# A change to a kernel

A Trainium2 kernel in raw Bass. Each change is traced through the code before it is run; then its result is given, and at the end why.

## The inputs

From the reference program:

~~~python
D_MODEL = 1024
BATCH = 1
SEQ = 256
DEPTH = 2
DEC_BATCH = 8
DEC_SEQ = 4
PAST_LEN = 2048
PAGE_SIZE = 128
N_A_LAYERS = DEPTH // 2
N_B_LAYERS = DEPTH - N_A_LAYERS
N_DENSE = (DEPTH + 1) // 2
N_MOE = DEPTH // 2
CONV_CH = D_MODEL
CONV_W = 31
HEAD_DIM = 64
N_HEADS = D_MODEL // HEAD_DIM
N_KV_HEADS = 4
GROUP = N_HEADS // N_KV_HEADS
WINDOW = 128
BLOCK = WINDOW
NUM_BUCKETS = 32
MAX_DISTANCE = 128
D_FF = 2816
N_EXPERTS = 8
TOP_K = 2
D_FF_EXPERT = 3584
EPS = 1e-6
kernel_name = 'yoco_conformer_swa_sink_moe_step'
_drawn_inputs = setup_inputs
def setup_inputs(seed: int = 0) -> dict:
    key = jax.random.key(seed)
    ks = iter(jax.random.split(key, 40))
    def nrm(shape, scale):
        return jax.random.normal(next(ks), shape, jnp.float32) * scale
    def gain(shape):
        return 1.0 + nrm(shape, 0.02)
    HD = N_HEADS * HEAD_DIM
    return {
        'x_prompt': nrm((BATCH, SEQ, D_MODEL), 1.0),
        'x_sample': nrm((DEC_BATCH, DEC_SEQ, D_MODEL), 1.0),
        'state_conv': nrm((N_A_LAYERS, DEC_BATCH, CONV_W - 1, CONV_CH), 0.5),
        'cache_k_win': nrm((DEC_BATCH, WINDOW, N_KV_HEADS, HEAD_DIM), 1.0),
        'cache_v_win': nrm((DEC_BATCH, WINDOW, N_KV_HEADS, HEAD_DIM), 1.0),
        'g_conv_norm': gain((N_A_LAYERS, D_MODEL)),
        'w_pw1': nrm((N_A_LAYERS, D_MODEL, 2 * CONV_CH), D_MODEL ** -0.5),
        'b_pw1': nrm((N_A_LAYERS, 2 * CONV_CH), 0.02),
        'w_dw': nrm((N_A_LAYERS, CONV_W, CONV_CH), CONV_W ** -0.5),
        'b_dw': nrm((N_A_LAYERS, CONV_CH), 0.02),
        'g_ln': gain((N_A_LAYERS, CONV_CH)),
        'b_ln': nrm((N_A_LAYERS, CONV_CH), 0.02),
        'w_pw2': nrm((N_A_LAYERS, CONV_CH, D_MODEL), CONV_CH ** -0.5),
        'b_pw2': nrm((N_A_LAYERS, D_MODEL), 0.02),
        'g_kv_norm': gain((D_MODEL,)),
        'w_kv': nrm((D_MODEL, 2 * N_KV_HEADS * HEAD_DIM), D_MODEL ** -0.5),
        'g_k_norm': gain((HEAD_DIM,)),
        'g_attn_norm': gain((N_B_LAYERS, D_MODEL)),
        'w_q': nrm((N_B_LAYERS, D_MODEL, HD), D_MODEL ** -0.5),
        'g_q_norm': gain((N_B_LAYERS, HEAD_DIM)),
        'sinks': nrm((N_B_LAYERS, N_HEADS), 1.0),
        'w_o': nrm((N_B_LAYERS, HD, D_MODEL), HD ** -0.5),
        'rel_bias': nrm((NUM_BUCKETS, N_HEADS), 0.5),
        'g_ffn_norm': gain((N_DENSE, D_MODEL)),
        'w_gate': nrm((N_DENSE, D_MODEL, D_FF), D_MODEL ** -0.5),
        'w_up': nrm((N_DENSE, D_MODEL, D_FF), D_MODEL ** -0.5),
        'w_down': nrm((N_DENSE, D_FF, D_MODEL), D_FF ** -0.5),
        'g_moe_norm': gain((N_MOE, D_MODEL)),
        'w_router': nrm((N_MOE, D_MODEL, N_EXPERTS), D_MODEL ** -0.5),
        'w_e_gate': nrm((N_MOE, N_EXPERTS, D_MODEL, D_FF_EXPERT), D_MODEL ** -0.5),
        'w_e_up': nrm((N_MOE, N_EXPERTS, D_MODEL, D_FF_EXPERT), D_MODEL ** -0.5),
        'w_e_down': nrm((N_MOE, N_EXPERTS, D_FF_EXPERT, D_MODEL), D_FF_EXPERT ** -0.5),
    }
def setup_inputs(seed=0):
    import zlib
    import numpy as np
    out = dict(_drawn_inputs(seed))
    spreads = {}
    factors = {'g_kv_norm': 8.09,
     'g_attn_norm': 27.073,
     'g_q_norm': 35.761,
     'sinks': 18.446,
     'g_ffn_norm': 3.633,
     'b_ln': 2.754,
     'g_moe_norm': 8.0}
    for name, (base, spread) in spreads.items():
        noise = np.random.default_rng([zlib.crc32(name.encode()), seed]).standard_normal(out[name].shape)
        drawn = base * np.exp(spread * noise) if base else spread * noise
        out[name] = __import__('jax').numpy.asarray(drawn.astype(out[name].dtype))
    for name, factor in factors.items():
        out[name] = (out[name] * factor).astype(out[name].dtype)
    return out
~~~

## The kernel

This version passes the check below. Parts that the changes do not touch are left out, as marked.

~~~python
from contextlib import ExitStack
import numpy as np
import concourse.bass as bass
from concourse import mybir
F32 = mybir.dt.float32
F32R = mybir.dt.float32r
I32 = mybir.dt.int32
ALU = mybir.AluOpType
ACT = mybir.ActivationFunctionType
AX = mybir.AxisListType
P = 128
D = 1024
KT_D = D // P
SEQ, NB, DS = 256, 8, 4
NS = NB * DS
T = SEQ + NS
TT = [(0, 128), (128, 128), (256, NS)]
CW = 31
HD, NH, NKV, GR = 64, 16, 4, 4
WIN = 128
FF, FE, NE, TOP_K = 2816, 3584, 8, 2
FT = FF // P
FH = FT // 2
EPS = 1e-6
MASKED = -1e30
UNIT = 2048
BPU = UNIT // P
CH = 256
NCH = FE // CH
UPE = 3 * NCH
LAND, RING = 6, 4
RAW = 4
SLOTS = 128
PASSES = -(-T // SLOTS)
TURN_AT = 3
SCATTER_AT = KT_D + 2
NOT_HERE = 4096.0
DVE_CHANNELS = [0, 2, 4, 6]
PE_CHANNELS = [1, 3, 5, 7]
CONV_BEHIND = {3: 0, 5: 1, 7: 2}
TAPS_BEHIND = [9, 3, 3, 33, 3, 33, 3]
TAPS = 8
GROUPS = [range(a, min(a + TAPS, CW)) for a in range(0, CW, TAPS)]
DOWN_UNITS = -(-KT_D * FH // BPU)
U_PW1 = 0
U_PW2 = U_PW1 + KT_D
U_GU = [U_PW2 + KT_D // 2, 0]
U_DOWN = [U_GU[0] + FH, 0]
U_GU[1] = U_DOWN[0] + DOWN_UNITS
U_DOWN[1] = U_GU[1] + FH
U_K = U_DOWN[1] + DOWN_UNITS
U_V = U_K + 1
U_Q = U_V + 1
U_O = U_Q + KT_D // 2
DENSE = U_O + KT_D // 2
DOWN_LAST = KT_D * FH - BPU * (DOWN_UNITS - 1)
VEC = {}
# ... lines 58 to 63 left out
NVEC = _at
CON = {}
# ... lines 66 to 70 left out
NCON = _at
NREL = 33
RLEN = 384
def build(nc, io):
    with ExitStack() as ctx:
        def sb(name, shape, dt=F32, stack=ctx):
            return stack.enter_context(nc.sbuf_tensor(name, shape, dt))
        def sem(name):
            return ctx.enter_context(nc.semaphore(name))
        bank = [ctx.enter_context(nc.psum_tensor(f"bank{i}", [P, 512], F32)) for i in range(8)]
        STAT, MEAN = bank[7], bank[6]
# ... lines 82 to 84 left out
        X = sb("X", [P, KT_D, T])
# ... lines 86 to 93 left out
        def phase(*tensors):
            phases[0] += 1
            with ExitStack() as stack:
                return [sb(f"{n}_{phases[0]}", s, dt, stack) for n, s, dt in tensors]
# ... lines 98 to 113 left out
        bias, S, pT, SS, bias_o = phase(
            *attn, ("bias", [P, 2, GR, 2 * P], F32), ("S", [P, 2, GR * 2 * P], F32),
            ("pT", [P, 2, 512], F32), ("SS", [P, 4, WIN + NS], F32), ("bias_o", [P, 4, NB, DS], F32))[8:]
        raw_flat = raw[:].rearrange("p a t -> p (a t)")
        QZ = raw_flat[:, 0:16 * 64].rearrange("p (n b r) -> p n b r", n=2, b=NB)
# ... lines 119 to 123 left out
        moe = [("d_hi0", [P, UNIT], F32R), ("d_hi1", [P, UNIT], F32R),
               ("d_lo0", [P, UNIT], F32R), ("d_lo1", [P, UNIT], F32R),
               ("oe_hi", [SLOTS, D], F32R), ("oe_lo", [SLOTS, D], F32R), ("pick", [P, 3, SLOTS], F32),
               ("PT", [SLOTS, T], F32R), ("tok", [P, 3, 2], F32), ("slot_row", [SLOTS, 1], I32),
               ("slot_gate", [SLOTS, 1], F32), ("next_gate", [SLOTS, 1], F32), ("slot_of", [P, 3, PASSES * NE + 1], F32),
               ("gate_of", [P, 3, PASSES * NE + 1], F32), ("lg", [P, 6, 3, NE], F32), ("rt", [P, 3], F32),
               ("cmp", [P, 2, 3, NE, NE], F32), ("top", [P, 16], F32), ("trips", [1, 2], I32)]
        (d_hi0, d_hi1, d_lo0, d_lo1, oe_hi, oe_lo, pick, PT, tok, slot_row, slot_gate, next_gate, slot_of, gate_of, lg, rt,
         cmp_, top, trips, xe_hi, xe_lo, xt, silu_g, he, heT_hi, heT_lo) = phase(
            *moe, ("xe_hi", [P, D], F32R), ("xe_lo", [P, D], F32R), ("xt", [SLOTS, D], F32),
            ("silu_g", [P, CH], F32), ("he", [SLOTS, CH], F32), ("heT_hi", [P, CH], F32R), ("heT_lo", [P, CH], F32R))
        Hm, H_tok, zero_row = phase(*moe, ("Hm", [P, KT_D, T], F32), ("H_tok", [P, 3, D], F32),
                                    ("zero_row", [1, D], F32))[-3:]
        d_hi, d_lo = [d_hi0, d_hi1], [d_lo0, d_lo1]
        def v(name, k=0, n=1):
            a = VEC[name][0] + k
            return vec[:, a:a + n]
        def c(name):
            return con[:, CON[name][0]:CON[name][1]]
# ... lines 143 to 179 left out
        wo_done, x_attn = sem("wo_done"), sem("x_attn")
        hm_ready, lg_done, lg_ready, htok_done, htok_ready, ex_ready, sel_ready, pos_done, route_ready = (
            sem(n) for n in ("hm_ready", "lg_done", "lg_ready", "htok_done", "htok_ready", "ex_ready",
                             "sel_ready", "pos_done", "route_ready"))
        h_stored, rt_inverse, htok_scaled, rows_placed, rows_ready, gates_ready, xt_ready, oe_hi_ready, zero_made, pick_zero, zero_stored, rows_seen, gate_kept = (
            sem(n) for n in ("h_stored", "rt_inverse", "htok_scaled", "rows_placed", "rows_ready", "gates_ready",
                             "xt_ready", "oe_hi_ready", "zero_made", "pick_zero",
                             "zero_stored", "rows_seen", "gate_kept"))
        P_ready, gathered, xe_hi_ready, xe_ready, PT_done, PT_ready = (
            sem(n) for n in ("P_ready", "gathered", "xe_hi_ready", "xe_ready", "PT_done", "PT_ready"))
        esilu_ready, he_ready, heT_done, heT_hi_ready, heT_ready = (
            sem(n) for n in ("esilu_ready", "he_ready", "heT_done", "heT_hi_ready", "heT_ready"))
# ... lines 192 to 194 left out
        STEPS = [(0, 0), (0, 1), (1, 0), (1, 1), None, (2, 0), (2, 1), (3, 0), (3, 1)]
        TURNS = [0]
# ... lines 197 to 199 left out
        OUT_STEPS = [i for i, _step in enumerate(STEPS) if _step is None or _step[0] % 2 == 1]
        FIRST_UNITS = [(0, 0), (0, 1), (1, 0), (1, 1)]
        def sample_out(rows, ng, i):
            return bank[6][rows, 256 * ng:256 * ng + 256].rearrange("p (b i g t) -> p i g b t", b=NB, i=2, g=GR)[:, i]
        def sample_rows(dst, rows, ng):
            return dst[rows, GR * ng:GR * ng + GR, SEQ:T].rearrange("p g (b t) -> p g b t", b=NB)
        def h_number(a, k):
            return KT_D * a + k if a < 3 else 3 * KT_D + 2 * k + (a - 3)
        def toeplitz(head, n_heads, rows, first, cols):
            per_head = P * RLEN
            return bass.AP(tensor=io["rel_rows"].tensor, offset=head * per_head + first,
                           ap=[[RLEN - 1, rows], [per_head, n_heads], [1, cols]])
        h_rows = nc.dram_tensor("h_rows", [T + 1, D], F32, kind="Internal").ap()
# ... lines 213 to 252 left out
        def _(pe):
            def mm3(out, w, x, start, stop):
                pe.matmul(out, w[0], x[0], start=start, stop=False)
                pe.matmul(out, w[0], x[1], start=False, stop=False)
                return pe.matmul(out, w[1], x[0], start=False, stop=stop)
            def wblock(n, i):
                a, b = i * P, (i + 1) * P
                return w_hi[n % RING][:, a:b], w_lo[n % RING][:, a:b]
            def H(k, a=0, b=T):
                return H_hi[:, k, a:b], H_lo[:, k, a:b]
            def G(k):
                return G_hi[:, k, :], G_lo[:, k, :]
            def wait_h(a, k):
                m = h_number(a, k)
                pe.wait_ge(h_ready[m % 2], m // 2 + 1)
            def mean_part(q, k):
                pe.wait_ge(sq_ready, KT_D * q + k + 1)
                pe.matmul(STAT[:, 0:T], c("mean_d"), sq[:, k % 2, :], start=(k == 0),
                          stop=(k == KT_D - 1)).then_inc(sq_summed, 1)
# ... lines 272 to 274 left out
            def conv(m):
# ... lines 276 to 279 left out
                pe.wait_ge(u_ready, PE_CHANNELS[m] + 1)
                for g, taps in enumerate(GROUPS):
                    pe.wait_ge(diag_ready, CW * m + taps[-1] + 1)
                    for w in taps:
# ... lines 284 to 378 left out
            def head_mean(i):
                pe.wait_ge(kq_sq, i + 1)
                if i >= 2:
                    pe.wait_ge(kq_sd, i - 1)
                pe.matmul(bank[4 + i % 2][:, 0:T], c("mean_head"), sq[:, i % 2, :], start=True,
                          stop=True).then_inc(kq_ms, 1)
            pe.wait_ge(split, U_V + 1)
            for i, (t0, nt) in enumerate(TT):
                for k in range(KT_D):
                    a = k * 256
                    last = mm3(bank[2 + i // 2][0:nt, 256 * (i % 2):256 * (i % 2) + 256],
                               H(k, t0, t0 + nt), (w_hi[U_V % RING][:, a:a + 256], w_lo[U_V % RING][:, a:a + 256]),
                               k == 0, k == KT_D - 1)
                if i < 2:
# ... lines 393 to 396 left out
            pe.wait_ge(rr_ready, 4)
            for i, (t0, nt) in enumerate(TT):
                last = pe.matmul(bank[6][0:nt, i:i + 1], rr[:, t0:t0 + nt], c("mean_head")[:, 0:1], start=True, stop=True)
            last.then_inc(rt_done, 1)
            for t in range(KT_D):
# ... lines 402 to 496 left out
            def route_sums(k):
                pe.wait_ge(sq_ready, KT_D * 4 + k + 1)
                pe.wait_ge(hm_ready, k + 1)
                if k == 0:
                    pe.wait_ge(pick_zero, 1)
                    pe.matmul(STAT[:, 0:32], ident, pick[:, 0, 0:32], start=True, stop=False)
                for i, (t0, nt) in enumerate(TT):
                    last = pe.matmul(STAT[0:nt, i:i + 1], sq[:, k % 2, t0:t0 + nt], c("mean_d")[:, 0:1],
                                     start=False, stop=False)
                last.then_inc(sq_summed, 1)
                for i, (t0, nt) in enumerate(TT):
                    last = pe.matmul(STAT[0:nt, 8 + NE * i:8 + NE * i + NE], Hm[:, k, t0:t0 + nt], router[:, k, :],
                                     start=False, stop=False)
                if k == KT_D - 1:
                    pe.matmul(STAT[:, 0:32], ident, pick[:, 0, 0:32], start=False, stop=True).then_inc(lg_done, 1)
            def to_tokens(k):
                if k >= 4:
                    pe.wait_ge(htok_ready, 3)
                for i, (t0, nt) in enumerate(TT):
                    last = pe.transpose(bank[4 + i][0:nt, P * (k % 4):P * (k % 4) + P], Hm[:, k, t0:t0 + nt], ident)
                if k % 4 == 3:
                    last.then_inc(htok_done, 1)
            pe.wait_ge(o_ready, len(OUT_STEPS))
            for d in range(KT_D):
                n = U_O + d // 2
                pe.wait_ge(split, n + 1)
                if d >= 4:
                    pe.wait_ge(x_attn, d - 3)
                for k in range(KT_D):
                    last = mm3(bank[d % 4][:, 0:T], wblock(n, KT_D * (d % 2) + k), H(k), k == 0, k == KT_D - 1)
                last.then_inc(wo_done, 1)
                if d % 2:
                    pe.wait_ge(wo_done, d + 1)
                    pe.sem_inc(used, 1)
                if d >= 2:
                    route_sums(d - 2)
                    to_tokens(d - 2)
            pe.wait_ge(kv_stored, 80)
            pe.sem_inc(d_used, 2)
            for k in (KT_D - 2, KT_D - 1):
                route_sums(k)
            for k in (KT_D - 2, KT_D - 1):
                to_tokens(k)
            sel = lg[:, 1]
            pe.wait_ge(sel_ready, 1)
            for i, (t0, nt) in enumerate(TT):
                for j in range(i + 1):
                    m = TT[j][1]
                    pe.matmul(STAT[0:nt, 32 + NE * i:32 + NE * i + NE], (c("before") if j == i else c("ones"))[0:m, 0:nt],
                              sel[0:m, j, :], start=(j == 0), stop=(j == i))
            for j in range(3):
                m = TT[j][1]
                last = pe.matmul(STAT[:, 64:64 + NE], c("ones")[0:m, :], sel[0:m, j, :], start=(j == 0), stop=(j == 2))
            last.then_inc(pos_done, 1)
            def gather(trip, h):
                pe.wait_ge(xt_ready, 16 * (trip + 1))
                for k in range(4):
                    last = pe.transpose(bank[4 + h][:, P * k:P * k + P], xt[:, (4 * h + k) * P:(4 * h + k + 1) * P], ident)
                last.then_inc(gathered, 1)
            def slot_rows(out):
                for j, (t0, nt) in enumerate(TT):
                    last = pe.matmul(out[:, 0:2], pick[0:nt, j, :], tok[0:nt, j, :],
                                     start=(j == 0), stop=(j == 2))
                last.then_inc(rows_placed, 1)
            def turn_picks():
                for j, (t0, nt) in enumerate(TT):
                    last = pe.transpose(bank[4][:, t0:t0 + nt], pick[0:nt, j, :], ident[0:nt, 0:nt])
                last.then_inc(PT_done, 1)
            pe.wait_ge(P_ready, 1)
            slot_rows(bank[0])
            pe.wait_ge(htok_ready, 6)
            gather(0, 0)
            gather(0, 1)
            pe.wait_ge(route_ready, 1)
            n_trips = pe.value_load(trips[0:1, 1:2], min_val=NE, max_val=PASSES * NE)
            def back(trip, k, out=bank[7], banks=1):
                pe.wait_ge(oe_ready, trip * 2 + 2)
                pe.wait_ge(PT_ready, trip + 1)
                if k >= banks:
                    pe.wait_ge(y_added, trip * KT_D + (k - banks + 1))
                if banks == 1 and k == 0:
                    pe.wait_ge(gates_ready, trip + 1)
                pe.matmul(out[:, 0:T], oe_hi[:, P * k:P * k + P], PT[:, :], start=True, stop=False)
                pe.matmul(out[:, 0:T], oe_lo[:, P * k:P * k + P], PT[:, :], start=False, stop=True).then_inc(y_done, 1)
            def gate_up(trip, ch, h):
                n = DENSE + 2 * ch + h
                pe.wait_ge(split, trip * (2 * NCH) + n + 1)
                for k in range(4):
                    kk = 4 * h + k
                    last = mm3(bank[ch % 2][:, :], (xe_hi[:, kk * P:kk * P + P], xe_lo[:, kk * P:kk * P + P]),
                               (w_hi[n % RING][:, 512 * k:512 * k + 512], w_lo[n % RING][:, 512 * k:512 * k + 512]),
                               kk == 0, kk == KT_D - 1)
                last.then_inc(used, 1)
            pe.wait_ge(xe_ready, 1)
            gate_up(0, 0, 0)
            pe.wait_ge(xe_ready, 2)
            gate_up(0, 0, 1)
            with pe.Fori(0, n_trips) as trip:
                def turn(ch):
                    pe.wait_ge(he_ready, trip * NCH + ch + 1)
                    for k in range(2):
                        last = pe.transpose(bank[6][:, P * k:P * k + P], he[:, P * k:P * k + P], ident)
                    last.then_inc(heT_done, 1)
                def down(ch):
                    pe.wait_ge(heT_ready, trip * NCH + ch + 1)
                    if ch == 0:
                        pe.wait_ge(oe_ready, trip * 2 + 2)
                    pe.wait_ge(d_split, trip * NCH + ch + 1 + 2)
                    for h in range(2):
                        for k in range(2):
                            a = D * k + 512 * h
                            last = mm3(bank[2 + h][:, :], (heT_hi[:, P * k:P * k + P], heT_lo[:, P * k:P * k + P]),
                                       (d_hi[ch % 2][:, a:a + 512], d_lo[ch % 2][:, a:a + 512]),
                                       ch == 0 and k == 0, ch == NCH - 1 and k == 1)
                    last.then_inc(d_used, 1)
                for ch in range(NCH):
                    if ch + 1 < NCH:
                        gate_up(trip, ch + 1, 0)
                        turn(ch)
                        gate_up(trip, ch + 1, 1)
# ... lines 617 to 627 left out
                    if ch == SCATTER_AT + 1:
                        with pe.If(trip < n_trips - 1):
                            pe.wait_ge(PT_ready, trip + 2)
                            gather(trip + 1, 0)
                            gather(trip + 1, 1)
                    if ch == TURN_AT:
                        turn_picks()
                    if ch == TURN_AT + 3:
                        with pe.If(trip < n_trips - 1):
                            pe.wait_ge(P_ready, trip + 2)
                            slot_rows(bank[5])
            for k in range(KT_D):
                back(n_trips, k, bank[4 + k % 4], 4)
        @block.scalar
        def _(act):
# ... lines 643 to 645 left out
            def hi_to(m):
                nonlocal n_hi
                while n_hi < min(m, DENSE):
                    n = n_hi
                    act.wait_ge(landed[n % LAND], 16 * (n // LAND + 1))
                    if n >= RING:
                        act.wait_ge(used, n - RING + 1)
                    cols = DOWN_LAST * P if n in (U_DOWN[0] + DOWN_UNITS - 1, U_DOWN[1] + DOWN_UNITS - 1) else UNIT
                    act.copy(w_hi[n % RING][:, 0:cols], land[n % LAND][:, 0:cols]).then_inc(hi_done, 1)
                    n_hi += 1
            def square(q, src, k):
                if KT_D * q + k >= 2:
                    act.wait_ge(sq_summed, KT_D * q + k - 1)
                act.activation(sq[:, k % 2, :], src[:, k, :], ACT.Square).then_inc(sq_ready, 1)
            def root(q):
                act.wait_ge(sq_summed, KT_D * (q + 1))
                act.activation(sd[:], STAT[:, 0:T], ACT.Sqrt, bias=c("eps")).then_inc(sd_ready, 1)
            def h_hi(a, k, dst):
                m = h_number(a, k)
                act.wait_ge(raw_ready, m + 1)
                act.copy(dst[:, k, :], raw[:, m % RAW, :]).then_inc(h_hi_ready, 1)
# ... lines 667 to 675 left out
            def diagonals(m, g):
                if m >= 1:
                    act.wait_ge(diag_used, len(GROUPS) * (m - 1) + g + 1)
                for w in GROUPS[g]:
                    act.activation(diag[:, g, w - GROUPS[g][0], :], ident, ACT.Identity,
                                   scale=w_dw[:, PE_CHANNELS[m], w:w + 1]).then_inc(diag_ready, 1)
            def conv_out(m):
                act.wait_ge(cv_done, m + 1)
                act.activation(C[:, PE_CHANNELS[m], 0:SEQ], bank[4 + m % 2][:, 0:SEQ], ACT.Identity,
                               bias=v("b_dw", PE_CHANNELS[m])).then_inc(cp_ready, 1)
# ... lines 686 to 749 left out
            def head_copy(i):
                act.wait_ge(kq_done, i + 1)
                act.copy(K[:, i, :] if i < 2 else Q[:, i - 2, :], bank[i if i < 2 else (i - 2) % 4][:, 0:T]).then_inc(kq_copied, 1)
            def head_square(i):
                src = K[:, i, :] if i < 2 else Q[:, i - 2, :]
                act.wait_ge(kq_scaled, i + 1)
                if i >= 2:
                    act.wait_ge(kq_ms, i - 1)
                act.activation(sq[:, i % 2, :], src, ACT.Square).then_inc(kq_sq, 1)
            def head_root(i):
                act.wait_ge(kq_ms, i + 1)
                if i >= 2:
                    act.wait_ge(kq_ready, i - 1)
                act.activation(raw[:, 2 + i % 2, :], bank[4 + i % 2][:, 0:T], ACT.Sqrt, bias=c("eps")).then_inc(kq_sd, 1)
# ... lines 764 to 774 left out
            act.wait_ge(rt_ready, 1)
            for i, (t0, nt) in enumerate(TT):
                last = act.activation(V[0:nt, i, :], bank[2 + i // 2][0:nt, 256 * (i % 2):256 * (i % 2) + 256],
                                      ACT.Identity, scale=r_tok[0:nt, i:i + 1])
# ... lines 779 to 840 left out
                    per_head = P * RLEN
                    for two in range(2):
                        for dst, first, cols in ((bias_c, P - 1, WIN), (bias_n, 2 * P - 1, DS)):
                            act.dma_start(dst[64 * two:64 * two + 64, :],
                                          bass.AP(tensor=io["rel_rows"].tensor, offset=first,
                                                  ap=[[per_head, NH], [RLEN - 1, DS], [1, cols]])).then_inc(in_bias_s, 16)
            o_hi(len(STEPS) - 1)
            def expert_hi(trip, ch, j):
                u = 3 * ch + j
                act.wait_ge(landed[(DENSE + u) % LAND], trip * (16 * UPE // LAND) + 16 * ((DENSE + u) // LAND + 1))
                if j < 2:
                    n = DENSE + 2 * ch + j
                    act.wait_ge(used, trip * (2 * NCH) + n - RING + 1)
                    act.copy(w_hi[n % RING][:], land[(DENSE + u) % LAND][:]).then_inc(hi_done, 1)
                else:
                    act.wait_ge(d_used, trip * NCH + ch + 1)
                    act.copy(d_hi[ch % 2][:], land[(DENSE + u) % LAND][:]).then_inc(d_hi_done, 1)
            def h_tok(h):
                if h == 0:
                    act.wait_ge(kv_stored, 80)
                act.wait_ge(htok_done, h + 1)
                if h == 1:
                    act.wait_ge(rt_inverse, 1)
                for i, (t0, nt) in enumerate(TT):
                    if h == 0:
                        act.copy(H_tok[0:nt, i, 0:512], bank[4 + i][0:nt, :]).then_inc(htok_ready, 1)
                    else:
                        act.activation(H_tok[0:nt, i, 512:1024], bank[4 + i][0:nt, :], ACT.Identity,
                                       scale=rt[0:nt, i:i + 1]).then_inc(htok_ready, 1)
            for k in range(KT_D):
                act.wait_ge(x_attn, k + 1)
                square(4, X, k)
                if k % 2 and k < KT_D - 1:
                    expert_hi(0, *FIRST_UNITS[k // 2])
                if k == 5:
                    h_tok(0)
            act.wait_ge(lg_done, 1)
            act.activation(rt[:], STAT[:, 0:3], ACT.Sqrt, bias=c("eps")).then_inc(sd_ready, 1)
            act.wait_ge(lg_ready, 1)
            act.activation(lg[:, 2], lg[:, 3], ACT.Exp).then_inc(ex_ready, 1)
            h_tok(1)
            act.wait_ge(htok_scaled, 3)
            act.wait_ge(htok_ready, 6)
            for i, (t0, nt) in enumerate(TT):
                act.dma_start(h_rows[t0:t0 + nt, :], H_tok[0:nt, i, :]).then_inc(h_stored, 16)
            expert_hi(0, *FIRST_UNITS[3])
            expert_hi(0, 0, 2)
            expert_hi(0, 1, 2)
            act.wait_ge(route_ready, 1)
            n_trips = act.value_load(trips[0:1, 1:2], min_val=NE, max_val=PASSES * NE)
            def xe_split(first, h):
                act.wait_ge(gathered, first + h + 1)
                act.copy(xe_hi[:, 512 * h:512 * h + 512], bank[4 + h][:, :]).then_inc(xe_hi_ready, 1)
            def silu(trip, ch):
                act.wait_ge(used, trip * (2 * NCH) + DENSE + 2 * ch + 2)
                act.activation(silu_g[:], bank[ch % 2][:, 0:CH], ACT.Silu).then_inc(esilu_ready, 1)
            xe_split(0, 0)
            xe_split(0, 1)
            silu(0, 0)
            with act.Fori(0, n_trips) as trip:
                for ch in range(NCH):
                    if ch > 0:
                        silu(trip, ch)
                    if ch == SCATTER_AT:
                        act.wait_ge(PT_done, trip + 1)
                        act.wait_ge(y_done, trip * KT_D + KT_D)
                        act.copy(PT[:, :], bank[4][:, 0:T]).then_inc(PT_ready, 1)
                    if 2 <= ch + 1 < NCH:
                        expert_hi(trip, ch + 1, 2)
                    elif ch + 1 == NCH:
                        with act.If(trip < n_trips - 1):
                            xe_split((trip + 1) * 2, 0)
                            xe_split((trip + 1) * 2, 1)
                            expert_hi(trip, NCH, 1)
                            expert_hi(trip, NCH + 1, 0)
                    if ch + 2 == NCH:
                        with act.If(trip < n_trips - 1):
                            expert_hi(trip, NCH, 0)
                    act.wait_ge(heT_done, trip * NCH + ch + 1)
                    act.wait_ge(d_used, trip * NCH + ch + 2)
                    act.copy(heT_hi[:], bank[6][:, 0:CH]).then_inc(heT_hi_ready, 1)
                    if ch + 2 < NCH:
                        expert_hi(trip, ch + 2, 0)
                        expert_hi(trip, ch + 2, 1)
                    elif ch + 1 == NCH:
                        with act.If(trip < n_trips - 1):
                            expert_hi(trip, NCH + 1, 1)
                            silu(trip, NCH)
                            expert_hi(trip, NCH, 2)
                act.wait_ge(d_used, trip * NCH + NCH + 2)
                act.wait_ge(gates_ready, trip + 1)
                for h in range(2):
                    act.activation(oe_hi[:, 512 * h:512 * h + 512], bank[2 + h][:, :], ACT.Identity,
                                   scale=slot_gate[:, 0:1]).then_inc(oe_hi_ready, 1)
                with act.If(trip < n_trips - 1):
                    expert_hi(trip, NCH + 1, 2)
        @block.vector
        def _(dve):
            count = [0]
            def seq(ins):
                count[0] += 1
                ins.then_inc(dve_seq, 1)
                dve.wait_ge(dve_seq, count[0])
            n_lo = 0
            def lo_to(m):
                nonlocal n_lo
                while n_lo < min(m, DENSE):
                    n = n_lo
                    cols = DOWN_LAST * P if n in (U_DOWN[0] + DOWN_UNITS - 1, U_DOWN[1] + DOWN_UNITS - 1) else UNIT
                    dve.wait_ge(hi_done, n + 1)
                    dve.tensor_tensor(w_lo[n % RING][:, 0:cols], land[n % LAND][:, 0:cols],
                                      w_hi[n % RING][:, 0:cols].bitcast(F32), ALU.subtract).then_inc(split, 1)
                    n_lo += 1
            def inverse_root(q):
                dve.wait_ge(sd_ready, q + 1)
                dve.reciprocal(rr[:], sd[:]).then_inc(rr_ready, 1)
                dve.wait_ge(rr_ready, q + 1)
            def h_lo_odd(a, k, hi, lo):
                m = h_number(a, k)
                dve.wait_ge(h_hi_ready, m + 1)
                dve.tensor_tensor(lo[:, k, :], raw[:, m % RAW, :], hi[:, k, :].bitcast(F32),
                                  ALU.subtract).then_inc(h_ready[1], 1)
            def gained(a, gain, k):
                m = h_number(a, k)
                dve.wait_ge(h_ready[m % 2], m // 2 - 1)
                dve.tensor_scalar(raw[:, m % RAW, :], X[:, k, :], v(gain, k), None, ALU.mult).then_inc(raw_ready, 1)
# ... lines 967 to 1002 left out
            def sample_conv(j):
                out = C[:, j, SEQ:T]
                first = Us[:, j, :, 0:1]
                windows = bass.AP(tensor=first.tensor, offset=first.offset,
                                  ap=[list(first.ap[0]), [DS + CW - 1, NB], [1, DS], [1, CW]])
                dve.wait_ge(u_ready, j + 1)
                seq(dve.tensor_tensor(win[:], windows, w_dw[:, j, :].unsqueeze(1).unsqueeze(1).to_broadcast(
                    [P, NB, DS, CW]), ALU.mult))
                seq(dve.tensor_reduce(out.rearrange("p (b t) -> p b t", b=NB), win[:], AX.X, ALU.add))
                dve.tensor_scalar(out, out, v("b_dw", j), None, ALU.add).then_inc(cs_ready, 1)
# ... lines 1013 to 1102 left out
            def head_norm(i, out, gain):
                dve.wait_ge(kq_sd, i + 1)
                seq(dve.reciprocal(raw[:, i % 2, :], raw[:, 2 + i % 2, :]))
                dve.scalar_tensor_tensor(out=out, in0=out, scalar=gain, in1=raw[:, i % 2, :],
                                         op0=ALU.mult, op1=ALU.mult).then_inc(kq_ready, 1)
# ... lines 1108 to 1200 left out
            o_lo(len(STEPS) - 1)
            def expert_lo(trip, ch, j):
                n, slot = DENSE + 2 * ch + j, (DENSE + 3 * ch + j) % LAND
                dve.wait_ge(hi_done, trip * (2 * NCH) + n + 1)
                dve.tensor_tensor(w_lo[n % RING][:], land[slot][:], w_hi[n % RING][:].bitcast(F32),
                                  ALU.subtract).then_inc(split, 1)
            dve.wait_ge(kv_stored, 80)
            dve.memset(oe_hi[:].bitcast(F32), 0.0).then_inc(oe_ready, 1)
            dve.memset(oe_lo[:].bitcast(F32), 0.0).then_inc(oe_ready, 1)
            dve.memset(pick[:], 0.0).then_inc(pick_zero, 1)
            dve.memset(PT[:].bitcast(F32), 0.0).then_inc(PT_ready, 1)
            dve.memset(zero_row[:], 0.0).then_inc(zero_made, 1)
            seq(dve.tensor_reduce(top[:, 13:14], c("before"), AX.X, ALU.add))
            for i, (t0, nt) in enumerate(TT):
                dve.tensor_scalar(tok[:, i, 0:1], top[:, 13:14], float(T - t0 - (P - 1)), None, ALU.add)
            for d in range(KT_D):
                dve.wait_ge(wo_done, d + 1)
                dve.tensor_tensor(X[:, d, :], bank[d % 4][:, 0:T], X[:, d, :], ALU.add).then_inc(x_attn, 1)
                dve.wait_ge(x_attn, d + 1)
                dve.tensor_scalar(Hm[:, d, :], X[:, d, :], v("g_moe", d), None, ALU.mult).then_inc(hm_ready, 1)
                if d % 2 and d < KT_D - 1:
                    expert_lo(0, *FIRST_UNITS[d // 2])
            LG, SEL, EX, DIFF, TMP, COMB = (lg[:, i] for i in range(6))
            dve.wait_ge(sd_ready, 5)
            dve.reciprocal(rt[:], rt[:]).then_inc(rt_inverse, 1)
            dve.wait_ge(rt_inverse, 1)
            dve.wait_ge(lg_done, 1)
            seq(dve.tensor_tensor(LG, STAT[:, 8:8 + 3 * NE].rearrange("p (i e) -> p i e", i=3),
                                  rt[:].unsqueeze(2).to_broadcast([P, 3, NE]), ALU.mult))
            seq(dve.tensor_reduce(top[:, 0:3], LG, AX.X, ALU.max))
            dve.tensor_tensor(DIFF, LG, top[:, 0:3].unsqueeze(2).to_broadcast([P, 3, NE]),
                              ALU.subtract).then_inc(lg_ready, 1)
            other = LG.unsqueeze(2).to_broadcast([P, 3, NE, NE])
            mine = LG.unsqueeze(3).to_broadcast([P, 3, NE, NE])
            tie = c("tie").rearrange("p (e f) -> p e f", e=NE).unsqueeze(1).to_broadcast([P, 3, NE, NE])
            dve.tensor_tensor(cmp_[:, 0], other, mine, ALU.is_gt)
            seq(dve.tensor_tensor(cmp_[:, 1], other, mine, ALU.is_equal))
            seq(dve.tensor_tensor(cmp_[:, 1], cmp_[:, 1], tie, ALU.mult))
            seq(dve.tensor_tensor(cmp_[:, 0], cmp_[:, 0], cmp_[:, 1], ALU.add))
            seq(dve.tensor_reduce(TMP, cmp_[:, 0], AX.X, ALU.add))
            dve.tensor_scalar(SEL, TMP, TOP_K - 0.5, None, ALU.is_lt).then_inc(sel_ready, 1)
            dve.wait_ge(sel_ready, 1)
            dve.wait_ge(ex_ready, 1)
            seq(dve.tensor_tensor(EX, EX, SEL, ALU.mult))
            seq(dve.tensor_reduce(top[:, 4:7], EX, AX.X, ALU.add))
            seq(dve.reciprocal(top[:, 4:7], top[:, 4:7]))
            seq(dve.tensor_tensor(COMB, EX, top[:, 4:7].unsqueeze(2).to_broadcast([P, 3, NE]), ALU.mult))
            seq(dve.tensor_scalar(TMP, SEL, -NOT_HERE, NOT_HERE, ALU.mult, ALU.add))
            dve.wait_ge(pos_done, 1)
            dve.tensor_tensor(TMP[:, 0:2, :], TMP[:, 0:2, :], STAT[:, 32:32 + 2 * NE].rearrange("p (i e) -> p i e", i=2), ALU.add)
            seq(dve.tensor_tensor(TMP[0:NS, 2, :], TMP[0:NS, 2, :], STAT[0:NS, 32 + 2 * NE:32 + 3 * NE], ALU.add))
            for p in range(PASSES):
                dve.tensor_copy(gate_of[:, :, NE * p:NE * p + NE], COMB)
                last = dve.tensor_scalar(slot_of[:, :, NE * p:NE * p + NE], TMP, -float(SLOTS * p), None, ALU.add)
            seq(last)
            def place(t):
                dve.tensor_copy(tok[:, :, 1:2], gate_of[:, :, bass.ds(t, 1)])
                for i, (t0, nt) in enumerate(TT):
                    last = dve.tensor_scalar(pick[0:nt, i, :], c("iota")[0:nt, :], slot_of[0:nt, i, bass.ds(t, 1)],
                                             None, ALU.is_equal)
                last.then_inc(P_ready, 1)
            def slot_row_of(n, src):
                dve.wait_ge(rows_placed, n)
                dve.tensor_copy(next_gate[:], src[:, 1:2]).then_inc(gate_kept, 1)
                dve.tensor_scalar(slot_row[:], src[:, 0:1], -1.0, float(T), ALU.mult, ALU.add).then_inc(rows_ready, 1)
            place(0)
            slot_row_of(1, bank[0])
            dve.wait_ge(gate_kept, 1)
            dve.tensor_copy(slot_gate[:], next_gate[:]).then_inc(gates_ready, 1)
            seq(dve.tensor_reduce(top[:, 8:9], STAT[:, 64:64 + NE], AX.X, ALU.max))
            seq(dve.tensor_scalar(top[:, 9:10], top[:, 8:9], SLOTS + 0.5, 1.0, ALU.is_gt, ALU.add))
            seq(dve.tensor_scalar(top[:, 10:11], top[:, 8:9], 2 * SLOTS + 0.5, None, ALU.is_gt))
            seq(dve.tensor_tensor(top[:, 11:12], top[:, 9:10], top[:, 10:11], ALU.add))
            seq(dve.tensor_scalar(top[:, 12:13], top[:, 11:12], float(NE), None, ALU.mult))
            dve.tensor_copy(trips[0:1, 0:2], top[0:1, 11:13]).then_inc(route_ready, 1)
            dve.wait_ge(route_ready, 1)
            n_trips = dve.value_load(trips[0:1, 1:2], min_val=NE, max_val=PASSES * NE)
            def xe_rest(first, h):
                dve.wait_ge(xe_hi_ready, first + h + 1)
                dve.tensor_tensor(xe_lo[:, 512 * h:512 * h + 512], bank[4 + h][:, :],
                                  xe_hi[:, 512 * h:512 * h + 512].bitcast(F32), ALU.subtract).then_inc(xe_ready, 1)
            def add_back(trip, k, src=bank[7]):
                dve.wait_ge(y_done, trip * KT_D + k + 1)
                dve.tensor_tensor(X[:, k, :], src[:, 0:T], X[:, k, :], ALU.add).then_inc(y_added, 1)
            def expert_down_lo(trip, ch):
                slot = (DENSE + 3 * ch + 2) % LAND
                dve.wait_ge(d_hi_done, trip * NCH + ch + 1)
                dve.tensor_tensor(d_lo[ch % 2][:], land[slot][:], d_hi[ch % 2][:].bitcast(F32),
                                  ALU.subtract).then_inc(d_split, 1)
            def gated(trip, ch):
                dve.wait_ge(esilu_ready, trip * NCH + ch + 1)
                dve.tensor_tensor(he[:], silu_g[:], bank[ch % 2][:, CH:2 * CH], ALU.mult).then_inc(he_ready, 1)
            expert_lo(0, *FIRST_UNITS[3])
            expert_down_lo(0, 0)
            xe_rest(0, 0)
            xe_rest(0, 1)
            expert_down_lo(0, 1)
            gated(0, 0)
            with dve.Fori(0, n_trips) as trip:
                for ch in range(NCH):
                    if ch > 0:
                        gated(trip, ch)
                    if 2 <= ch + 1 < NCH:
                        expert_down_lo(trip, ch + 1)
                    if ch == TURN_AT + 1:
                        with dve.If(trip < n_trips - 1):
                            dve.wait_ge(PT_done, trip + 1)
                            place(trip + 1)
                    if ch == NCH - 1:
                        with dve.If(trip < n_trips - 1):
                            xe_rest((trip + 1) * 2, 0)
                            xe_rest((trip + 1) * 2, 1)
                            expert_lo(trip, NCH, 1)
                            expert_lo(trip, NCH + 1, 0)
                    dve.wait_ge(heT_hi_ready, trip * NCH + ch + 1)
                    dve.tensor_tensor(heT_lo[:], bank[6][:, 0:CH], heT_hi[:].bitcast(F32),
                                      ALU.subtract).then_inc(heT_ready, 1)
                    if ch + 2 < NCH:
                        expert_lo(trip, ch + 2, 0)
                        expert_lo(trip, ch + 2, 1)
                    elif ch + 2 == NCH:
                        with dve.If(trip < n_trips - 1):
                            expert_lo(trip, NCH, 0)
                    else:
                        with dve.If(trip < n_trips - 1):
                            expert_lo(trip, NCH + 1, 1)
                            gated(trip, NCH)
                            expert_down_lo(trip, NCH)
                    if 1 <= ch <= KT_D:
                        add_back(trip, ch - 1)
                    if ch == TURN_AT + 4:
                        with dve.If(trip < n_trips - 1):
                            slot_row_of(trip + 2, bank[5])
                for h in range(2):
                    dve.wait_ge(oe_hi_ready, trip * 2 + h + 1)
                    dve.scalar_tensor_tensor(out=oe_lo[:, 512 * h:512 * h + 512], in0=bank[2 + h][:, :],
                                             scalar=slot_gate[:, 0:1], in1=oe_hi[:, 512 * h:512 * h + 512].bitcast(F32),
                                             op0=ALU.mult, op1=ALU.subtract).then_inc(oe_ready, 1)
                with dve.If(trip < n_trips - 1):
                    dve.wait_ge(oe_ready, trip * 2 + 4)
                    dve.wait_ge(gate_kept, trip + 2)
                    dve.tensor_copy(slot_gate[:], next_gate[:]).then_inc(gates_ready, 1)
                    expert_down_lo(trip, NCH + 1)
            for k in range(KT_D):
                add_back(n_trips, k, bank[4 + k % 4])
        @block.gpsimd
        def _(pool):
            def h_lo_even(a, tiles, hi, lo):
                for k in tiles:
                    pool.wait_ge(h_hi_ready, h_number(a, k) + 1)
                    pool.tensor_tensor(lo[:, k, :], raw[:, h_number(a, k) % RAW, :], hi[:, k, :].bitcast(F32),
                                       ALU.subtract).then_inc(h_ready[0], 1)
# ... lines 1353 to 1364 left out
            pool.dma_start(io["conv_p"], Up[:, :, SEQ:SEQ + CW - 1]).then_inc(conv_stored, 16)
            pool.dma_start(io["conv_s"], Us[:]).then_inc(conv_stored, 16)
            h_lo_even(1, range(0, KT_D, 2), H_hi, H_lo)
            h_lo_even(2, range(0, KT_D, 2), G_hi, G_lo)
            for f in range(FT):
                pool.wait_ge(a_hi_ready, f + 1)
                pool.tensor_tensor(A_lo[:, f % (FH + 1), :], raw[:, f % RAW, :],
                                   A_hi[:, f % (FH + 1), :].bitcast(F32), ALU.subtract).then_inc(a_ready, 1)
            h_lo_even(3, range(KT_D), H_hi, H_lo)
            pool.dma_start(io["v_s"][:, 0:WIN - DS, :].rearrange("b s n -> s b n"), io["vc"][DS:WIN, :, :]).then_inc(kv_stored, 16)
            pool.wait_ge(rr_ready, 4)
            for i in range(2 + KT_D):
                dst = K[:, i, :] if i < 2 else Q[:, i - 2, :]
                pool.wait_ge(kq_copied, i + 1)
                pool.tensor_tensor(dst, dst, rr[:], ALU.mult).then_inc(kq_scaled, 1)
            pool.wait_ge(kq_ready, 2 + KT_D)
            pool.memset(QZ, 0.0).then_inc(qz_zero, 1)
            pool.wait_ge(qz_zero, 1)
            for ng in range(2):
                for i in range(2):
                    rows = slice(HD * i, HD * i + HD)
                    a = (2 * ng + i) * GR * DS
                    last = pool.tensor_copy(QZ[rows, ng, :, a:a + GR * DS].rearrange("p b (g t) -> p b g t", g=GR),
                                            sample_rows(Q, rows, ng).rearrange("p g b t -> p b g t"))
            last.then_inc(qz_ready, 1)
            pool.wait_ge(kc_ready, 1)
            pool.wait_ge(v_ready, 1)
            pool.dma_start(io["k_p"], K[:, :, P:2 * P]).then_inc(kv_stored, 16)
            pool.dma_start(io["k_s"], KC[:]).then_inc(kv_stored, 16)
            pool.dma_start(io["v_p"], V[:, 1, :]).then_inc(kv_stored, 16)
            pool.dma_start(bass.AP(tensor=io["v_s"].tensor, offset=(WIN - DS) * 256,
                                   ap=[[WIN * 256, NB], [256, DS], [1, 256]]), V[0:NS, 2, :]).then_inc(kv_stored, 16)
            def gather_rows(trip):
                pool.wait_ge(rows_ready, trip + 1)
                pool.sem_inc(rows_seen, 1)
                pool.indirect_dma_start(xt[:], None, h_rows[:, :],
                                        bass.IndirectOffsetOnAxis(ap=slot_row[:, 0:1], axis=0)).then_inc(xt_ready, 16)
            pool.sem_inc(d_split, 2)
            pool.wait_ge(zero_made, 1)
            pool.dma_start(h_rows[T:T + 1, :], zero_row[:]).then_inc(zero_stored, 16)
            pool.wait_ge(rt_inverse, 1)
            for i, (t0, nt) in enumerate(TT):
                pool.wait_ge(htok_ready, i + 1)
                pool.tensor_scalar(H_tok[0:nt, i, 0:512], H_tok[0:nt, i, 0:512], rt[0:nt, i:i + 1], None,
                                   ALU.mult).then_inc(htok_scaled, 1)
            pool.wait_ge(h_stored, 48)
            pool.wait_ge(zero_stored, 16)
            gather_rows(0)
            pool.wait_ge(route_ready, 1)
            n_trips = pool.value_load(trips[0:1, 1:2], min_val=NE, max_val=PASSES * NE)
            with pool.Fori(1, n_trips) as trip:
                gather_rows(trip)
def _t5_bucket(dist):
    n = np.maximum(dist, 0)
    exact = 16
    large = exact + (np.log(np.maximum(n, 1) / exact) / np.log(128 / exact) * (32 - exact)).astype(np.int32)
    return np.where(n < exact, n, np.minimum(large, 31)).astype(np.int32)
def _constants():
    con = np.zeros((P, NCON), np.float32)
    def put(name, a):
        lo, hi = CON[name]
        con[:, lo:hi] = a
    part = np.arange(P)
    put("ident", np.eye(P))
    put("mean_d", 1.0 / D)
    put("mean_head", (part[:, None] // HD == part[None, :] // HD) / HD)
    put("ones", 1.0)
    put("before", part[:, None] < part[None, :])
    put("iota", np.arange(SLOTS)[None, :])
    pair, seq_of_col = np.arange(4)[None, :, None], (np.arange(NS) // DS)[None, None, :]
    own = (2 * pair + (part // 64)[:, None, None]) == seq_of_col
    put("own_new", np.where(own, 0.0, MASKED).reshape(P, 4 * NS))
    put("tie", (np.arange(NE)[None, :] < np.arange(NE)[:, None]).reshape(1, -1))
    put("eps", EPS)
    dist = 255 - np.arange(RLEN)
    valid = (dist >= 0) & (dist < WIN)
    buckets = np.zeros((NREL, RLEN), np.float32)
    buckets[_t5_bucket(dist)[valid], np.arange(RLEN)[valid]] = 1.0
    buckets[NREL - 1] = np.where(valid, 0.0, MASKED)
    return con, buckets
def _blocks(w):
    r, n = w.shape
    return w.reshape(r // P, P, n // P, P).transpose(0, 2, 1, 3)
def _layout(i):
    f = {k: np.asarray(a) for k, a in i.items()}
    ch = lambda a: a.reshape(KT_D, P).T
    x = np.concatenate([f["x_prompt"].reshape(SEQ, D), f["x_sample"].reshape(NS, D)])
    x = x.reshape(T, KT_D, P).transpose(2, 1, 0)
    parts = {
        "g_conv": ch(f["g_conv_norm"]), "b_a": ch(f["b_pw1"][0, :D]), "b_g": ch(f["b_pw1"][0, D:]),
        "b_dw": ch(f["b_dw"]), "g_ln": ch(f["g_ln"]), "b_ln": ch(f["b_ln"]), "b_pw2": ch(f["b_pw2"]),
        "g_ffn": ch(f["g_ffn_norm"]), "g_kv": ch(f["g_kv_norm"]), "g_attn": ch(f["g_attn_norm"]),
        "g_moe": ch(f["g_moe_norm"]), "g_k": np.tile(f["g_k_norm"], 2)[:, None],
        "g_q": np.tile(f["g_q_norm"][0], 2)[:, None],
        "sink_row": np.tile(np.repeat(f["sinks"][0], DS), 2)[:, None],
        "sinks": np.tile(f["sinks"][0][None, :], (P, 1)),
# ... lines 1461 to 1500 left out
OUTS = {"y": [P, KT_D, T], "conv_p": [P, KT_D, CW - 1], "conv_s": [P, KT_D, NB, DS + CW - 1],
        "k_p": [P, 2, WIN], "k_s": [P, 2, NB, WIN + DS], "v_p": [WIN, 256], "v_s": [NB, WIN, 256]}
def kernel(**inputs):
# ... lines 1504 to 1507 left out
    io = {n[3:]: nc.dram_tensor(n, list(a.shape), F32, kind="ExternalInput").ap() for n, a in arrays.items()}
    for n, shape in OUTS.items():
        io[n] = nc.dram_tensor(f"out_{n}", shape, F32, kind="ExternalOutput").ap()
    io["rel_rows"] = nc.dram_tensor("rel_rows", [NH * P * RLEN], F32, kind="Internal").ap()
# ... lines 1512 to 1522 left out
~~~

## The check

Each version is built for the chip and then run in the instruction-level simulator with its race detector on. The run must end, and the outputs must be finite and agree with the reference within bounds. A version can fail by a data race, a semaphore race, a deadlock, NaN or inf, wrong values, a read of memory that it has not written, or a refusal by the build. The simulator fills memory that was never written with NaN and refuses most reads of bytes that still belong to an earlier tile.

## Change 1, to the kernel above

~~~diff
--- before.py
+++ after.py
@@ -549,7 +549,7 @@
                 last = pe.matmul(STAT[:, 64:64 + NE], c("ones")[0:m, :], sel[0:m, j, :], start=(j == 0), stop=(j == 2))
             last.then_inc(pos_done, 1)
             def gather(trip, h):
-                pe.wait_ge(xt_ready, 16 * (trip + 1))
+                pe.wait_ge(xt_ready, 16 * trip)
                 for k in range(4):
                     last = pe.transpose(bank[4 + h][:, P * k:P * k + P], xt[:, (4 * h + k) * P:(4 * h + k + 1) * P], ident)
                 last.then_inc(gathered, 1)
@@ -562,11 +562,19 @@
                 for j, (t0, nt) in enumerate(TT):
                     last = pe.transpose(bank[4][:, t0:t0 + nt], pick[0:nt, j, :], ident[0:nt, 0:nt])
                 last.then_inc(PT_done, 1)
+            def pick_first(h):
+                for k in range(4):
+                    a = (4 * h + k) * P
+                    for i, (t0, nt) in enumerate(TT):
+                        last = pe.matmul(bank[4 + h][:, P * k:P * k + P], H_tok[0:nt, i, a:a + P], pick[0:nt, i, :],
+                                         start=(i == 0), stop=(i == 2))
+                last.then_inc(gathered, 1)
+            pe.wait_ge(htok_ready, 6)
+            pe.wait_ge(htok_scaled, 3)
             pe.wait_ge(P_ready, 1)
+            pick_first(0)
+            pick_first(1)
             slot_rows(bank[0])
-            pe.wait_ge(htok_ready, 6)
-            gather(0, 0)
-            gather(0, 1)
             pe.wait_ge(route_ready, 1)
             n_trips = pe.value_load(trips[0:1, 1:2], min_val=NE, max_val=PASSES * NE)
             def back(trip, k, out=bank[7], banks=1):
@@ -885,7 +893,6 @@
                 act.dma_start(h_rows[t0:t0 + nt, :], H_tok[0:nt, i, :]).then_inc(h_stored, 16)
             expert_hi(0, *FIRST_UNITS[3])
             expert_hi(0, 0, 2)
-            expert_hi(0, 1, 2)
             act.wait_ge(route_ready, 1)
             n_trips = act.value_load(trips[0:1, 1:2], min_val=NE, max_val=PASSES * NE)
             def xe_split(first, h):
@@ -896,6 +903,8 @@
                 act.activation(silu_g[:], bank[ch % 2][:, 0:CH], ACT.Silu).then_inc(esilu_ready, 1)
             xe_split(0, 0)
             xe_split(0, 1)
+            expert_hi(0, 1, 2)
+            act.wait_ge(h_stored, 48)
             silu(0, 0)
             with act.Fori(0, n_trips) as trip:
                 for ch in range(NCH):
@@ -1264,9 +1273,6 @@
                 dve.tensor_copy(next_gate[:], src[:, 1:2]).then_inc(gate_kept, 1)
                 dve.tensor_scalar(slot_row[:], src[:, 0:1], -1.0, float(T), ALU.mult, ALU.add).then_inc(rows_ready, 1)
             place(0)
-            slot_row_of(1, bank[0])
-            dve.wait_ge(gate_kept, 1)
-            dve.tensor_copy(slot_gate[:], next_gate[:]).then_inc(gates_ready, 1)
             seq(dve.tensor_reduce(top[:, 8:9], STAT[:, 64:64 + NE], AX.X, ALU.max))
             seq(dve.tensor_scalar(top[:, 9:10], top[:, 8:9], SLOTS + 0.5, 1.0, ALU.is_gt, ALU.add))
             seq(dve.tensor_scalar(top[:, 10:11], top[:, 8:9], 2 * SLOTS + 0.5, None, ALU.is_gt))
@@ -1290,12 +1296,15 @@
             def gated(trip, ch):
                 dve.wait_ge(esilu_ready, trip * NCH + ch + 1)
                 dve.tensor_tensor(he[:], silu_g[:], bank[ch % 2][:, CH:2 * CH], ALU.mult).then_inc(he_ready, 1)
-            expert_lo(0, *FIRST_UNITS[3])
-            expert_down_lo(0, 0)
             xe_rest(0, 0)
             xe_rest(0, 1)
+            expert_lo(0, *FIRST_UNITS[3])
+            slot_row_of(1, bank[0])
+            dve.wait_ge(gate_kept, 1)
+            dve.tensor_copy(slot_gate[:], next_gate[:]).then_inc(gates_ready, 1)
+            expert_down_lo(0, 0)
+            gated(0, 0)
             expert_down_lo(0, 1)
-            gated(0, 0)
             with dve.Fori(0, n_trips) as trip:
                 for ch in range(NCH):
                     if ch > 0:
@@ -1409,7 +1418,6 @@
                                    ALU.mult).then_inc(htok_scaled, 1)
             pool.wait_ge(h_stored, 48)
             pool.wait_ge(zero_stored, 16)
-            gather_rows(0)
             pool.wait_ge(route_ready, 1)
             n_trips = pool.value_load(trips[0:1, 1:2], min_val=NE, max_val=PASSES * NE)
             with pool.Fori(1, n_trips) as trip:
~~~

### Trace

1. Hunks in order.
- H1 (PE `gather`): the wait becomes `xt_ready >= 16*trip`; touches `xt`, bank[4+h].
- H2 (PE): new `pick_first(h)` multiplies `H_tok` by `pick` into bank[4], bank[5] and increments `gathered`; waits on `htok_ready` 6, `htok_scaled` 3, `P_ready` 1; `slot_rows(bank[0])` now follows; `gather(0,0)` and `gather(0,1)` are removed.
- H3, H4 (ACT): `expert_hi(0,1,2)` (`d_hi[1]`) moves behind `xe_split(0,1)`; new `wait_ge(h_stored, 48)` before `silu(0,0)`.
- H5, H6 (DVE): `slot_row_of(1, bank[0])` and the `slot_gate` copy move behind `xe_rest` and `expert_lo(0,1,1)`; `gated(0,0)` precedes `expert_down_lo(0,1)`.
- H7 (Pool): `gather_rows(0)` is removed, with its `rows_ready >= 1` wait, one `rows_seen` increment and 16 of `xt_ready`.

2. Aliasing. `phase` closes its stack on return, so both calls starting with `*moe` place their tails at the same base. Byte offsets per partition from that base:
- Loop phase: `xe_hi` 0–4096, `xe_lo` 4096–8192, `xt` 8192–12288, `silu_g` 12288–13312, `he` 13312–14336, `heT_hi` 14336–15360, `heT_lo` 15360–16384.
- Routing phase: `Hm` is 8·288·4 = 9216 bytes, 0–9216; `H_tok` 9216–21504 (tile 0: 9216–13312, tile 1: 13312–17408); `zero_row` 21504–25600.

So `xe_hi` and `xe_lo` lie on `Hm`, while `xt`, `silu_g`, `he` and `heT_*` lie on `H_tok`. `zero_row` overlaps none of them.

3. Operands of `pick_first`. Stationary `H_tok[0:nt, i, a:a+P]` is F32 SBUF, [128,128] or [32,128]; moving `pick[0:nt, i, :]` is F32, [nt,128], starting at the same partition 0. The output is [128,128] fp32 inside one bank. Both dtypes match, and the result is feature × slot, the layout that the transpose of `xt` produced. Writers: columns 0:512 come from ACT's copy and Pool's scaling, closed by `htok_scaled >= 3`; columns 512:1024 by `htok_ready >= 6`. `pick[0:nt]` is written by `place(0)`, closed by `P_ready >= 1`.

4. Accumulation. For k = 0: i = 0 starts, i = 1 and 2 add, in columns 0:128. For k = 1 the start clears the bank's written bits; the Trainium skill, PSUM — Partial Sum Buffer, states that only bits are cleared and the data stay. Group k = 0 is already complete, so its sums survive. Each slot column of `pick` holds at most one 1, and empty slots yield 0, the value that `zero_row` supplied. Tile 2 writes all 128 output partitions as well, because M is 128 and only K shrinks to 32.

5. Banks 4 and 5. Could ACT's `h_tok(1)` still be reading them? Those three activations carry the increments 4, 5, 6 of `htok_ready`, and PE waits for 6 first. Readers after the write: `xe_split(0,h)` waits `gathered >= h+1`, `xe_rest(0,h)` waits `xe_hi_ready >= h+1`, so ACT and DVE never share one bank. `gathered` still totals 2 before the loop, so `xe_split(2,0)` needing 3 is unchanged. The `xe_hi` write over `Hm` follows `gathered`, which follows `htok_ready` 6, hence `htok_done` 2 and PE's last `Hm` read.

6. Bank 0. `slot_rows(bank[0])` writes columns 0:2, DVE's `slot_row_of(1, ...)` reads them after `rows_placed >= 1`, and `gate_up(0,0,0)` overwrites the bank. Previously the reads came before `xe_rest`, so `xe_ready` covered them; now `xe_rest(0,0)` is issued earlier and `pe.wait_ge(xe_ready, 1)` says nothing about them. The remaining wait is `split >= DENSE+1`, from `expert_lo(0,0,0)` at d = 1, far earlier. What holds PE back? The printed line before is `pe.wait_ge(route_ready, 1)`, and `route_ready` is incremented by the `trips` copy, which now precedes `slot_row_of` on DVE. It orders nothing either.

7. The sequence by hand. PE: `pick_first(0)` (gathered 1), `pick_first(1)` (2), `slot_rows` (rows_placed 1), `route_ready` 1, `xe_ready >= 1`, `split >= DENSE+1`, then twelve matmuls into `bank[0][:, :]` with start on kk = 0. DVE: `xe_rest(0,0)` (xe_ready 1), `xe_rest(0,1)` (xe_ready 2), `expert_lo(0,1,1)` (split DENSE+4), then `dve.tensor_copy(next_gate[:], src[:, 1:2])` and the `slot_row` computation from `src[:, 0:1]`. PE is free to write bank[0] as soon as `xe_ready` is 1, while DVE still has two instructions ahead of its bank[0] reads. `gate_up(0,0,1)` waits only `xe_ready >= 2` and `split >= DENSE+2`, both produced before those reads. In the passing version the chain was `rows_ready` 1 → Pool gather → `xt_ready` 16 → `gathered` → `xe_ready`; H7 and H1/H2 remove it. No printed wait on `gate_kept`, `rows_ready`, `rows_seen` or `gates_ready` stands on PE between `slot_rows(bank[0])` and `gate_up(0,0,0)`, and that stretch is fully printed. The PE write and the DVE reads of bank[0] columns 0:2 are unordered on every schedule.

8. Aliases of `H_tok`. `silu(0,0)` writes `silu_g` over tile 0, read by the `h_rows` stores; the new `act.wait_ge(h_stored, 48)` closes that. PE's reads of `H_tok` end with `gathered` 2, which ACT awaited in `xe_split(0,1)`. `he` follows through `esilu_ready`, `heT_hi` sits later on ACT. Pool's first gather into `xt` follows `h_stored >= 48` and `rows_ready >= 2`, which comes from trip 0's `slot_rows(bank[5])`, after `pick_first` on PE.

9. `xt_ready` counts. Trip 0 calls `gather(1,h)` needing 16, supplied by `gather_rows(1)`, now the first DMA. Trip 3 calls `gather(4,h)` needing 64 from gathers 1–4. With n_trips = 8, trip 6 needs 112 from gathers 1–7; trip 7 skips. One gather is in flight at a time, since `gather_rows(2)` needs `rows_ready >= 3` from trip 1. The counts agree.

10. `rows_seen` loses one increment. No wait on it is printed, and the omitted lines are not examined. On `slot_row`, the write of `slot_row_of(1)` has no reader now, and `slot_row_of(2)` is later on DVE, behind `add_back(0, 0)`, whose `y_done` comes from PE's `back(0, 0)` after `gates_ready >= 1`.

11. Cycles from the reordering. ACT: `expert_hi(0,1,1)` needs `used >= DENSE` (n = DENSE+3, minus 4, plus 1), from the `wo` loop; `expert_hi(0,0,2)` and `expert_hi(0,1,2)` need `d_used` 1 and 2, given by `pe.sem_inc(d_used, 2)`. DVE: `gated(0,0)` needs `silu(0,0)`, which needs `used >= DENSE+2` from both `gate_up` calls; their inputs `xe_ready` 2 and `split` DENSE+2 come earlier on DVE. `expert_down_lo(0,1)` needs `d_hi_done` 2, issued on ACT before `silu`. The `d_split` order stays ch 0, then ch 1. The issuer of the weight loads is among the omitted lines; the printed waits form no cycle.

12. Weighing. Operands, accumulation groups, `xt_ready` counts and the `H_tok` aliases hold. The one fault found is in step 7: `gate_up(0,0,0)` writes bank[0] with no chain from the reads in the moved `slot_row_of(1, bank[0])`. It is structural, precedes the expert loop, and would corrupt `next_gate` and so the trip-0 gates only as a later consequence. The forecast is that the race detector reports a PSUM data race on bank[0] first.

Verdict before the run: it fails with a data race (chance of passing: 7 in 100).

### Result

The version failed with a data race.

~~~text
PsumBankConflict: PSUM bank conflict (core 0): DVE READ(bank0) and the earlier PE WRITE(bank0) both use PSUM bank 0, partitions 0-31, and nothing orders them: the earlier instruction is PE instruction #3107 and engine DVE is only synchronized with PE instructions through #3102.
Prior Instruction I-4742 :  PE Matmult out=[dt.float32@bank0_set:[[512, 128], [1, 512]]] in=[dt.float32r@w_lo0_set+512:[[2048, 128], [1, 512]], dt.float32r@xe_hi_5_set+128:[[1024, 128], [1, 128]]] start_tensor_calc=False stop_tensor_calc=False tile_size=(128, 128) tile_position=(0, 0) 
Current Instruction I-8117 : DVE TensorCopy wait:S[rows_placed]>=1 out=[dt.float32@next_gate_5_set:[[1, 128], [1, 1]]] in=[dt.float32@bank0_set+1:[[512, 128], [1, 1]]]  update:S[gate_kept]++1
~~~

## Trying a fix

Step 7 found it: PE #3107 is a `gate_up(0, 0, 0)` write to bank 0; I-8117 is the `next_gate` copy in `slot_row_of(1, bank[0])`. PE must await both reads. `gate_kept` covers one; `rows_ready` through restored Pool `rows_seen` covers the other, keeping its count.

~~~diff
--- before.py
+++ after.py
@@ -597,4 +597,6 @@
                 last.then_inc(used, 1)
             pe.wait_ge(xe_ready, 1)
+            pe.wait_ge(gate_kept, 1)
+            pe.wait_ge(rows_seen, 1)
             gate_up(0, 0, 0)
             pe.wait_ge(xe_ready, 2)
@@ -1419,4 +1421,6 @@
             pool.wait_ge(h_stored, 48)
             pool.wait_ge(zero_stored, 16)
+            pool.wait_ge(rows_ready, 1)
+            pool.sem_inc(rows_seen, 1)
             pool.wait_ge(route_ready, 1)
             n_trips = pool.value_load(trips[0:1, 1:2], min_val=NE, max_val=PASSES * NE)
~~~

Both bank 0 reads now precede the first `gate_up`. DVE reaches them without any result of that call, and Pool needs only the stores already issued, so no printed cycle appears. Second increments of `gate_kept`, `rows_ready` and `rows_seen` all follow `slot_rows(bank[5])`, hence the new waits. Restoring the first `rows_seen` also keeps any left-out wait on it satisfied. A second fault hidden in the moved work remains the main risk. Chance of passing: 86 in 100.

The patched version passed the check.

The pass confirms that both reads of bank 0 now precede the first `gate_up`; it was not run on a chip. It adds more order than needed: through `rows_seen`, PE also waits for `h_stored` and `zero_stored`, giving up that overlap, where a direct `rows_ready` wait in place of the `rows_seen` wait would order the same read (not run). "Pool needs only the stores already issued" is false: Pool also waits for `rows_ready`. Whether a left-out line waits on `rows_seen` cannot be told from the printed code, and the two parts of the patch were not run separately.

## Why change 1 failed

The deciding rule is that of the Trainium skill, PSUM — Partial Sum Buffer: two engines that use one bank and quadrant must be separated by a semaphore. Before the change three orders did this. PE's own wait for `xt_ready` in `gather(0, 0)` followed the Pool gather and so `rows_ready` 1, and `xe_ready` and `route_ready` also covered both reads, because they stood ahead of `xe_rest` and of the `trips` copy on DVE. The change removed all three.

A chip could be harmed too: for accesses that overlap in time that page reports a collision error and wrong reads, and an overwrite that lands before the reads would put expert projections into `next_gate` (not run).

The trace in hindsight. Step 7 decided it and holds. One statement in step 2 was inexact: by its own offsets `xt` (8192–12288) lies not only on `H_tok` but also on the last 1024 bytes of `Hm` (8192–9216). This is harmless, because the first gather into `xt` waits for `rows_ready >= 2`, long after PE's last read of `Hm`. Step 10 left the lost `rows_seen` increment open and step 11 left the issuer of the weight loads open, both on left-out lines. The patched version restores that increment, so its pass does not settle step 10's doubt. It keeps the other edits, and its pass settles step 11's doubt for the simulator only, along with the operands of `pick_first` and the `xt_ready` counts. The trace named no second fault.

To carry over. When a PSUM read is moved later in an engine's stream, find the next access to that bank and quadrant by another engine, and check that a wait ahead of it on that engine depends, directly or through other engines, on the read in its new position. Removing a gather can also remove the semaphore chain that gave this order.
